# A change to a kernel

A Trainium2 kernel in Tile. Each change is traced through the code before it is run; then its result is given, and at the end why.

## The inputs

From the reference program:

~~~python
D_MODEL = 1024
BATCH = 1
SEQ = 512
DEPTH = 1
DEC_BATCH = 1
DEC_SEQ = 64
PAST_LEN = 1024
CHUNK = 64
EPS = 1e-6
D_FF = 4096
SSD_HEADS = 16
SSD_HEAD_DIM = 64
SSD_WIDTH = SSD_HEADS * SSD_HEAD_DIM
SSD_GROUPS = 4
SSD_STATE = 128
SSD_CONV = 4
SSD_CONV_DIM = SSD_WIDTH + 2 * SSD_GROUPS * SSD_STATE
ATT_HEADS = 8
ATT_HEAD_DIM = 64
ATT_WIDTH = ATT_HEADS * ATT_HEAD_DIM
ATT_LEFT_CHUNKS = 8
ATT_PAST = ATT_LEFT_CHUNKS * CHUNK
REL_CLIP = 128
MLSTM_HEADS = 4
MLSTM_HEAD_DIM = 128
MLSTM_WIDTH = MLSTM_HEADS * MLSTM_HEAD_DIM
IN_SIZES = (SSD_WIDTH, SSD_CONV_DIM, SSD_HEADS,
            ATT_WIDTH, ATT_WIDTH, ATT_WIDTH,
            MLSTM_WIDTH, MLSTM_WIDTH, MLSTM_WIDTH, MLSTM_WIDTH, MLSTM_HEADS, MLSTM_HEADS,
            3 * D_MODEL)
IN_DIM = sum(IN_SIZES)
kernel_name = "hybrid_streaming_ssd_band_mlstm_step"
~~~

The reference program's inputs, by name, type and shape:

~~~text
x_prompt: float32 [1, 512, 1024]
x_sample: float32 [1, 64, 1024]
cache_attn_k: float32 [1, 1, 512, 8, 64]
cache_attn_v: float32 [1, 1, 512, 8, 64]
state_ssd: float32 [1, 1, 16, 64, 128]
state_ssd_conv: float32 [1, 1, 3, 2048]
state_mlstm_c: float32 [1, 1, 4, 128, 128]
state_mlstm_n: float32 [1, 1, 4, 128]
state_mlstm_m: float32 [1, 1, 4]
norm_ffn1: float32 [1, 1024]
w_ffn1_in: float32 [1, 1024, 8192]
w_ffn1_out: float32 [1, 4096, 1024]
norm_mix: float32 [1, 1024]
w_in: float32 [1, 1024, 9752]
ssd_conv_w: float32 [1, 4, 2048]
ssd_conv_b: float32 [1, 2048]
ssd_dt_bias: float32 [1, 16]
ssd_a_log: float32 [1, 16]
ssd_d: float32 [1, 16]
ssd_norm: float32 [1, 1024]
attn_rel_bias: float32 [1, 257, 8]
mlstm_gate_bias: float32 [1, 8]
mlstm_norm: float32 [1, 512]
w_proj_ssd: float32 [1, 1024, 1024]
w_proj_attn: float32 [1, 512, 1024]
w_proj_mlstm: float32 [1, 512, 1024]
w_out: float32 [1, 1024, 1024]
norm_ffn2: float32 [1, 1024]
w_ffn2_in: float32 [1, 1024, 8192]
w_ffn2_out: float32 [1, 4096, 1024]
final_norm: float32 [1024]
~~~

## The kernel

This version passes the check below. Parts that the changes do not touch are left out, as marked.

~~~python
from collections import deque
from contextlib import ExitStack, contextmanager, nullcontext
from functools import partial
import numpy as np
import concourse.bass as bass
import concourse.tile as tile
from concourse import mybir
from concourse.masks import make_identity
F32 = mybir.dt.float32
F32R = mybir.dt.float32r
AF = mybir.ActivationFunctionType
ALU = mybir.AluOpType
AX = mybir.AxisListType
T = 576
TP = 512
HALVES = ((0, 256), (256, 320))
CH = [(0, 128), (128, 128), (256, 128), (384, 128), (512, 64)]
NB = 51
NS = 123
FH = 288
NPLAIN = 4
BUFS = {"g": 9, "t": 5, "P": 4, "Q": 2, "bias": 2}
FBUFS = {"P": 5, "g": 5, "s": 3}
WBUFS = {"wr": 5, "wx": 4, "wy": 2, "ph": 6, "pl": 6}
PBUFS = {"s": 2, "x": 2, "v": 1}
NWARM = 14
AHEAD = 5
EVAC = 300
NGATES = {10: 0, 11: 4}
STAY = (8, 9, 10, 11)
ORDER = [(c[0], int(c[1])) for c in "a0 a1 m0 s0 a2 a3 s1 m1 s2 m2 s3 m3".split()]
TC = {"schedule_with_timeline_sim": True}
C_G1, C_GM, C_GS, C_G2, C_GF = 0, 8, 16, 24, 32
C_D = 40
C_CW = 48
C_CB = 112
C_ML = 128
C_GB = 132
C_AL = 183
C_M0 = 134
C_CS = 135
C_N = 203
O_Z, O_X, O_B, O_C, O_DT = 0, 1024, 2048, 2560, 3072
O_AQ, O_AK, O_AV = 3088, 3600, 4112
O_MQ, O_MK, O_MV, O_MO, O_MI, O_MF = 4624, 5136, 5648, 6160, 6672, 6676
O_GS, O_GA, O_GM = 6680, 7704, 8728
class Rows(list):
    def __getitem__(self, at):
        p, k, t = at
        return super().__getitem__(k)[p, t]
class Hybrid:
    def __init__(self, ctx, tc, I, O):
        self.tc, self.nc, self.I, self.O = tc, tc.nc, I, O
        self.op = None
        self.stay = {}
        self.plan = []
        self.splan = []
        self.ahead = {}
        self.pin = {}
        self.b_i = 0
        self.jobs, self.gap, self.side = deque(), 0, iter(())
        nc = self.nc
        self.const = ctx.enter_context(tc.tile_pool(name="const", bufs=1))
        self.dram = ctx.enter_context(tc.tile_pool(name="scr", bufs=1, space=bass.MemoryType.DRAM))
        c = self.const
        self.R1 = c.tile([128, 8, T], F32, name="R1")
        self.rs = c.tile([128, T], F32, name="rs")
        self.small = ctx.enter_context(tc.tile_pool(name="small", bufs=8, reuse_waits="tile"))
        self.wt = ctx.enter_context(tc.tile_pool(name="wt", bufs=1, reuse_waits="tile"))
        self.xs = self.dram.tile([128, 8, T], F32, name="xs")
        self.ys = [self.dram.tile([128, T], F32, name=f"ys{i}") for i in range(16)]
        self.gs = [self.dram.tile([128, T], F32, name=f"gs{i}") for i in range(24)]
        self.scr = self.dram.tile([24, T], F32, name="scr_rows")
    @contextmanager
    def pools(self, name, **which):
        with ExitStack() as s:
            for n, kw in which.items():
                kw = kw or {}
                setattr(self, n, s.enter_context(self.tc.tile_pool(name=name + n, bufs=1, reuse_waits="tile", **kw)))
            yield
    PS = dict(space=bass.MemoryType.PSUM)
    def operand_tiles(self, pool):
        TG, ops = {}, {}
        for group in ((self.T_X1,), (self.T_X4,), (self.T_X3, self.T_A11), (self.T_A22,), (self.T_A21, self.T_X2)):
            n = len(group)
            hl = [pool.tile([128, n, 4, FH], F32R, name=f"T{p}{n}{group[0]}") for p in "HL"]
            TG[group[0]] = hl
            for i, t in enumerate(group):
                ops[t] = [v[:, i, :, :] for v in hl]
        return TG, ops
    def pair_of(self, pool, shape, names):
        return [pool.tile(shape, F32R, name=n) for n in names]
    @contextmanager
    def ffn_phase(self, name):
        with self.wide(name), self.pools(name, tp=None, wp=None):
            self.mixer = False
            self.TG, self.T = self.operand_tiles(self.tp)
            self.hidden = ExitStack()
            self.hidden_tiles(name)
            yield
            self.hidden.close()
    @contextmanager
    def wide(self, name):
        with self.pools(name, acc=self.PS, psp=self.PS):
            self.pbufs = {"x": 2}
            self.banks, self.bank_i = 6, 0
            yield
    def hidden_tiles(self, name):
        self.hidden.close()
        self.hidden.enter_context(self.pools(name, yp=dict(side="right"), qp=dict(side="right")))
        self.sqp = self.qp, {"na": 1, "sq": 2}
        self.YH, self.YL = self.pair_of(self.yp, [128, 8, T], ("YH", "YL"))
    def t(self, tag, shape=(128, T)):
        pool = self.gp if tag == "g" else self.fp
        return pool.tile(list(shape), F32, name=tag, tag=tag, bufs=BUFS[tag])
    def P(self, shape=(128, T)):
        pool, bufs = (self.fp, BUFS["P"]) if self.mixer else (self.wp, FBUFS["P"])
        return pool.tile(list(shape), F32, name="P", tag="P", bufs=bufs)
    def Q(self, shape=(128, 5, 128)):
        return self.fp.tile(list(shape), F32, name="Q", tag="Q", bufs=BUFS["Q"])
    def unit(self, shape, tag, bufs):
        return self.fp.tile(list(shape), F32, name=tag, tag=tag, bufs=bufs)
    def b(self, step, r0):
        i = 2 + self.b_i % 2 * 3
        self.b_i += 1
        self.nc.scalar.dma_start(self.R1[:, i:i + 2, :], self.rows(r0, 128, step))
        return [self.R1[:, i + j, :] for j in range(3)]
    def bank(self):
        i = self.bank_i % self.banks
        self.bank_i += 1
        return self.acc.tile([128, 512], F32, name="acc", tag=f"acc{i}", bufs=1)
    def half_bank(self, i):
        return self.acc.tile([128, 512], F32, name="acc", tag=f"acc{i}", bufs=1)[:, :FH]
    def ps(self, tag):
        return self.psp.tile([128, 512], F32, name="ps_" + tag, tag=tag, bufs=self.pbufs[tag])
    def squares(self, tag):
        pool, bufs = self.sqp
        if pool is self.op:
            return self.op.tile([128, T], F32, name=bufs[tag], tag=bufs[tag], bufs=2)[:, :320]
        if pool is self.wp:
            o = self.ring("wr") if tag == "na" else pool.tile([128, T], F32, name="g", tag="g", bufs=FBUFS["g"])
            return o[:, :320]
        return pool.tile([128, 320], F32, name=tag, tag=tag, bufs=bufs[tag])
    def sm(self):
        return self.small.tile([128, 8], F32, name="sm", tag="sm")
    def setup(self):
        nc, c = self.nc, self.const
        self.cst = c.tile([128, C_N], F32, name="cst")
        self.ones = c.tile([128, 128], F32, name="ones")
        nc.gpsimd.memset(self.ones, 1.0)
        self.mhalf = c.tile([128, 1], F32, name="mhalf")
# ... lines 152 to 154 left out
        for _ in range(NWARM):
            nc.tensor.matmul(warm[:, :128], self.ones, self.ones, start=True, stop=True)
        self.ident = c.tile([128, 128], F32, name="ident")
        make_identity(nc, self.ident)
        self.mask = c.tile([128, 128], F32, name="mask")
        nc.gpsimd.affine_select(out=self.mask, in_=self.ones, compare_op=ALU.is_ge, fill=0.0,
                                base=0, pattern=[[1, 128]], channel_multiplier=-1)
        self.zero = c.tile([128, 3], F32, name="zero")
        nc.gpsimd.memset(self.zero, 0.0)
    def weights(self, desc):
        nc = self.nc
        if desc in self.ahead:
            return self.ahead.pop(desc)
        i = len(self.plan)
        self.plan.append(desc)
        out = []
        for c in range(0, 1024, 512):
            w = self.ring("wr")
            nc.sync.dma_start(w, self.I["wblk"][i][:, c:c + 512])
            out.append(self.parts(w))
        return out
    def ring(self, tag, dt=F32, shape=(128, 512)):
        pool = self.gp if tag == "wy" else self.wt
        return pool.tile(list(shape), dt, name=tag, tag=tag, bufs=WBUFS[tag])
    def parts(self, src):
        n = src.shape[1]
        return self.split(src, self.ring("ph", F32R)[:, :n], self.ring("pl", F32R)[:, :n])
    def col(self, name, n0):
        return (name, 0, 1024, n0, 128), [(0, 128, 8)]
    def matmuls(self, ps, h, parts, c0, step, nk, xh, xl, k0):
        nc = self.nc
        a, n = HALVES[h]
        for k in range(nk):
            o = k * step + c0
            hi, lo = parts[o // 512]
            wsl = slice(o % 512, o % 512 + 128)
            for i, (wt, xx) in enumerate(((hi, xh), (hi, xl), (lo, xh))):
                nc.tensor.matmul(ps[:, :n], wt[:, wsl], xx[:, k0 + k, a:a + n],
                                 start=(k == 0 and i == 0), stop=(k == nk - 1 and i == 2))
    def gemm(self, tiles, xh, xl, k0=0, half_major=False, order=(0, 1)):
# ... lines 195 to 207 left out
        for desc, outs in tiles:
            wt = self.weights(desc)
            for c0, evac in outs:
                for h in range(2):
# ... lines 212 to 214 left out
                    evac(h, ps[:, :n], slice(a, a + n))
    def split(self, src, hi, lo):
        self.nc.scalar.copy(hi, src)
        self.nc.vector.tensor_tensor(lo, src, hi.bitcast(F32), op=ALU.subtract)
        return hi, lo
    def sumsq(self, x, k, h, acc, first=None):
        nc = self.nc
        a, n = HALVES[h]
        if first is True or first is None and k == 0:
            nc.scalar.activation(acc[:, :n], x[:, k, a:a + n], AF.Square)
            return
        sq = self.squares("sq")
        nc.scalar.activation(sq[:, :n], x[:, k, a:a + n], AF.Square)
        nc.vector.tensor_tensor(acc[:, :n], acc[:, :n], sq[:, :n], op=ALU.add)
    def rsqrt(self, r, src, m, scale, eps=1e-6):
        nc = self.nc
        first = nc.vector.tensor_scalar(r[:, :m], src, scale, eps, op0=ALU.mult, op1=ALU.add)
        second = nc.gpsimd.tensor_tensor(r[:, :m], r[:, :m], self.mhalf.broadcast_to([128, m]), op=ALU.pow)
        return first.ins, second.ins
    def total(self, sqs, n, pt):
        for c in range((n + 127) // 128):
            L = min(128, n - c * 128)
            for i, sq in enumerate(sqs):
                last = self.nc.tensor.matmul(pt[:L, c:c + 1], sq[:, c * 128:c * 128 + L], self.ones[:, 0:1],
                                             start=(i == 0), stop=(i == len(sqs) - 1))
        return last.ins
    def spread(self, pt, n):
        nc = self.nc
        r = self.sm()
        m = n // 128
        first = self.rsqrt(r, pt[:, :m], m, 1.0 / 1024)
        if n % 128:
            nc.vector.tensor_scalar(r[:64, m:m + 1], pt[:64, m:m + 1], 1.0 / 1024, 1e-6, op0=ALU.mult, op1=ALU.add)
            nc.gpsimd.tensor_tensor(r[:64, m:m + 1], r[:64, m:m + 1], self.mhalf[:64], op=ALU.pow)
        ps = self.ps("x")
        for c in range((n + 127) // 128):
            L = min(128, n - c * 128)
            nc.tensor.matmul(ps[:, c * 128:c * 128 + L], r[:L, c:c + 1].broadcast_to([L, 128]), self.ident[:L, :L],
                             start=True, stop=True)
        return ps, first
    def scaled(self, x, g0, hi, lo, k, sl, tile=False):
        nc = self.nc
        g = self.cst[:, g0 + k:g0 + k + 1]
        x = x if tile else x[:, k, sl]
        nc.scalar.activation(hi[:, k, sl], x, AF.Copy, scale=g)
        nc.vector.scalar_tensor_tensor(lo[:, k, sl], x, g, hi[:, k, sl].bitcast(F32),
                                       op0=ALU.mult, op1=ALU.subtract)
    def norm(self, x, g0, hi, lo):
        nc = self.nc
        with self.tc.high_priority(offset=1500):
            for h, (a, n) in enumerate(HALVES):
                sl = slice(a, a + n)
                acc = self.squares("na")
                for k in range(8):
                    self.scaled(x, g0, hi, lo, k, sl)
                    self.sumsq(x, k, h, acc)
                pt = self.ps("x")
                self.total([acc], n, pt)
                nc.scalar.copy(self.rs[:, sl], self.spread(pt, n)[0][:, :n])
    def norm_first(self, x, g0, hi, lo, pin):
        nc, tc = self.nc, self.tc
        after = []
        for h, (a, n) in enumerate(HALVES):
            sl = slice(a, a + n)
            sq = self.s0.tile([128, 8, n], F32, name="sq0", tag=f"sq{h}")
            pt = self.ps("x")
            with ExitStack() as order:
                for i in after:
                    order.enter_context(tc.issue_after(i))
                for k in range(8):
                    self.scaled(x, g0, hi, lo, k, sl)
                    nc.gpsimd.tensor_tensor(sq[:, k, :], x[:, k, sl], x[:, k, sl], op=ALU.mult)
                    if k:
                        nc.vector.tensor_tensor(sq[:, 0, :], sq[:, 0, :], sq[:, k, :], op=ALU.add)
                with tc.high_priority(offset=1500):
                    last = self.total([sq[:, 0, :]], n, pt)
                    if h == 0:
                        self.pin[pin] = last
                    ps, after = self.spread(pt, n)
                    nc.scalar.copy(self.rs[:, sl], ps[:, :n])
    def norm_out(self, x, g0, out):
        nc = self.nc
        with self.tc.high_priority(offset=1500):
            for h in (1, 0):
                a, n = HALVES[h]
                sl = slice(a, a + n)
                acc = self.squares("na")
                pt = self.ps("x")
                for k in range(8):
                    if h == 0 and k == 7:
                        sq = self.squares("sq")
                        nc.scalar.activation(sq[:, :n], x[:, k, sl], AF.Square)
                        self.total([acc, sq], n, pt)
                    else:
                        self.sumsq(x, k, h, acc)
                    nc.scalar.activation(x[:, k, sl], x[:, k, sl], AF.Copy, scale=self.cst[:, g0 + k:g0 + k + 1])
                if h:
                    self.total([acc], n, pt)
                    ps, _ = self.spread(pt, n)
                    rb = self.rs[:, :320]
                    nc.scalar.copy(rb, ps[:, :n])
                else:
                    r = self.sm()
                    self.rsqrt(r, pt[:, :2], 2, 1.0 / 1024)
        tr = [self.bank() for _ in range(4)]
        for k in range(8):
            for c in range(2):
                nc.tensor.transpose(tr[2 * c + k // 4][:, (k % 4) * 128:(k % 4 + 1) * 128],
                                    x[:, k, c * 128:(c + 1) * 128], self.ident)
        for i in range(4):
            o = self.ring("wr")
            if i % 2:
                nc.vector.tensor_scalar(o, tr[i], r[:, i // 2:i // 2 + 1], None, op0=ALU.mult)
            else:
                nc.scalar.activation(o, tr[i], AF.Copy, scale=r[:, i // 2:i // 2 + 1])
            eng = nc.sync if i % 2 else nc.scalar
            eng.dma_start(out[0][i // 2 * 128:(i // 2 + 1) * 128, i % 2 * 512:(i % 2 + 1) * 512], o)
        a, n = HALVES[1]
        sl = slice(a, a + n)
        for k in range(8):
            eng = nc.gpsimd if k % 2 else nc.vector
            eng.tensor_tensor(x[:, k, sl], x[:, k, sl], rb, op=ALU.mult)
            if k % 4 == 3:
                nc.sync.dma_start(out[1].rearrange("(k p) t -> p k t", p=128)[:, k - 3:k + 1, :], x[:, k - 3:k + 1, sl])
    def operands(self, x, g0, kk):
        nc = self.nc
        put = lambda src, t: self.split(src, *(v[:, :, kk, :] for v in self.TG[t]))
        buf = lambda tag: self.op.tile([128, 2, FH], F32, name=tag, tag=tag, bufs=2)
        b1, b2 = buf("xk"), buf("xk")
        for xk, k in ((b1, kk), (b2, kk + 4)):
            nc.vector.scalar_tensor_tensor(xk.rearrange("p h t -> p (h t)"), x[:, k, :],
                                           self.cst[:, g0 + k:g0 + k + 1], self.rs, op0=ALU.mult, op1=ALU.mult)
        put(b1[:, 0:1, :], self.T_X4)
        put(b2[:, 1:2, :], self.T_X1)
        d1 = buf("xd")
        nc.vector.tensor_tensor(d1, b1, b2[:, 1:2, :].broadcast_to([128, 2, FH]), op=ALU.subtract)
        put(d1, self.T_X3)
        d2 = buf("xd")
        nc.vector.tensor_tensor(d2[:, 0, :], b1[:, 1, :], b1[:, 0, :], op=ALU.subtract)
        nc.vector.tensor_tensor(d2[:, 1, :], b2[:, 0, :], b1[:, 0, :], op=ALU.subtract)
        put(d2, self.T_A21)
        d3 = buf("xd")[:, 0:1, :]
        nc.vector.tensor_tensor(d3, b2[:, 1:2, :], b2[:, 0:1, :], op=ALU.subtract)
        put(d3, self.T_A22)
    T_X3, T_A11, T_A21, T_X2, T_A22, T_X4, T_X1 = range(7)
    def fetch_sums(self, desc):
        nc = self.nc
        i = len(self.splan)
        self.splan.append(desc)
        w = desc[4] * 128
        src = self.I["sblk"][i].rearrange("p (q c) -> p q c", q=4)[:, :, :w]
        x12 = self.ring("wx", shape=(128, 2, 512))[:, :, :w]
        nc.sync.dma_start(x12, src[:, 0:2, :])
        return {"x12": x12, "src": src}, lambda: nc.gpsimd.dma_start(x12, src[:, 1:3, :], accum_op=ALU.add)
    def fetch(self, raw):
        for q in (2, 3, 0) if self.mixer else (0, 2, 3):
            raw[q] = self.ring("wr")[:, :raw["src"].shape[2]]
            self.nc.sync.dma_start(raw[q], raw["src"][:, q, :])
    def operand(self, raw, t):
        x12 = raw["x12"]
        add = lambda o, one, two: self.nc.gpsimd.tensor_tensor(o, one, two, op=ALU.add)
        if not self.mixer:
            if t in (self.T_X3, self.T_X4):
                add(x12[:, 0, :], x12[:, 0, :], raw[2 if t == self.T_X3 else 3])
            x3 = x4 = x12[:, 0, :]
        else:
            if t in (self.T_X3, self.T_X4) and "x3" not in raw:
                raw["x3"], raw["x4"] = self.ring("wy"), self.ring("wy")
                add(raw["x3"], x12[:, 0, :], raw[2])
                add(raw["x4"], raw["x3"], raw[3])
            x3, x4 = raw.get("x3"), raw.get("x4")
        return self.parts({self.T_X1: x12[:, 0, :], self.T_X2: x12[:, 1, :], self.T_X3: x3, self.T_X4: x4,
                           self.T_A11: raw[0], self.T_A22: raw[2], self.T_A21: raw[3]}[t])
    def stream(self, seq, order, banks):
        uses = [(n - d, t) for n in range(len(seq) + 1) for d, t in order if 0 <= n - d < len(seq)]
        raw, ops, st, begin = {}, {}, {}, {}
        def make(n, t):
            for m in range(n, min(n + 3, len(seq))):
                if m not in raw:
                    raw[m], begin[m] = self.fetch_sums(seq[m][0])
                if m in begin and (m < n + 2 or t == self.T_X3):
                    begin.pop(m)()
                if m < n + 2 and 0 not in raw[m]:
                    self.fetch(raw[m])
            ops[n, t] = self.operand(raw[n], t)
        for i, (n, t) in enumerate(uses):
            for u in uses[(i + AHEAD if i else 0):i + AHEAD + 1]:
                make(*u)
            _, moving, on = seq[n]
            o = st.setdefault(n, {})
            first = t in (self.T_X1, self.T_X4, self.T_A11)
            if first:
                o[t] = self.half_bank(banks(n)[t])
            ps = o[{self.T_X4: self.T_X4, self.T_A21: self.T_X4, self.T_A11: self.T_A11}.get(t, self.T_X1)]
            self.product(ps, ops.pop((n, t)), moving[t], first)
            with nullcontext() if self.mixer else self.tc.high_priority(offset=EVAC):
                on(t, ps)
            if t == self.T_X2:
                del raw[n], st[n]
    def pairs(self, seq):
        nc = self.nc
        order = ((0, self.T_X1), (0, self.T_A11), (1, self.T_A22), (0, self.T_X4), (0, self.T_X3), (1, self.T_X2),
                 (0, self.T_A21))
        H = (slice(0, FH), slice(FH, T))
        def tmp(ps, scale):
            o = self.gp.tile([128, FH], F32, name="uv", tag="uv", bufs=4)
            with self.tc.high_priority(offset=EVAC):
                nc.scalar.activation(o, ps, AF.Copy, scale=scale)
            return o
        def emit(ps, scale, other=None, op=None):
            def go(dst, a=0, b=FH, func=None):
                with self.tc.high_priority(offset=EVAC):
                    if other is None:
                        nc.scalar.activation(dst, ps[:, a:b], func or AF.Copy, scale=scale)
                        return
                    nc.vector.scalar_tensor_tensor(dst, ps[:, a:b], scale, other[:, a:b], op0=ALU.mult, op1=op)
                if func:
                    nc.scalar.activation(dst, dst, func)
            return go
        def pair(tiles, done):
            ((name, c1), s1, put1), ((_, c2), s2, put2) = tiles
            o = {}
            def on(t, ps):
                if t == self.T_X1:
                    o["v"] = tmp(ps, s1)
                elif t == self.T_X4:
                    o["m6"] = tmp(ps, s2)
                elif t == self.T_A11:
                    put1(1, H[1], emit(ps, s1, o["v"], ALU.add))
                elif t == self.T_X3:
                    o["u"] = tmp(ps, s2)
                elif t == self.T_A21:
                    put2(1, H[1], emit(ps, s2, o["u"], ALU.subtract))
                elif t == self.T_A22:
                    put2(0, H[0], emit(ps, -s2, o["m6"], ALU.add))
                else:
                    put1(0, H[0], emit(ps, s1))
                    if done:
                        done()
            return (name, 0, c1, c2, 4), self.T, on
        self.stream([pair(*p) for p in seq], order, lambda n: {self.T_X1: n % 2, self.T_X4: 2, self.T_A11: 2})
    def tick(self):
        next(self.side, None)
        if self.gap:
            self.gap -= 1
        while not self.gap and self.jobs:
            gap = next(self.jobs[0], None)
            if gap is None:
                self.jobs.popleft()
            else:
                self.gap = gap
    def drain(self):
        for _ in self.side:
            pass
        for job in self.jobs:
            for _ in job:
                pass
        self.jobs.clear()
    def plain(self, tiles, half_major=False):
        def evac(scale, put):
            def go(h, ps, sl):
                def emit(dst, a=0, b=None, func=None):
                    b = ps.shape[1] if b is None else b
                    self.nc.vector.scalar_tensor_tensor(dst, ps[:, a:b], scale, self.rs[:, sl.start + a:sl.start + b],
                                                        op0=ALU.mult, op1=ALU.mult)
                    if func:
                        self.nc.scalar.activation(dst, dst, func)
                put(h, sl, emit)
            return go
        self.gemm([((name, 0, 1024, c, 128), [(0, evac(scale, put))]) for (name, c), scale, put in tiles],
                  self.XH, self.XL, half_major=half_major)
    def product(self, ps, ops, moving, start):
        self.tick()
        hi, lo = ops
        th, tl = moving
        nk = hi.shape[1] // 128
        for kk in range(nk):
            wsl = slice(kk * 128, (kk + 1) * 128)
            for i, (wt, xx) in enumerate(((hi, th), (hi, tl), (lo, th))):
                self.nc.tensor.matmul(ps, wt[:, wsl], xx[:, kk, :], start=(start and kk == 0 and i == 0),
                                      stop=(kk == nk - 1 and i == 2), skip_group_check=True)
    def swiglu(self, done):
        nc = self.nc
        s = {}
        def on(t, ps):
            if t == self.T_X1:
                s["g"] = self.wp.tile([128, 2, FH], F32, name="g", tag="g", bufs=FBUFS["g"])
                nc.scalar.copy(s["g"][:, 1, :], ps)
            elif t == self.T_A11:
                nc.vector.tensor_tensor(s["g"][:, 1, :], ps, s["g"][:, 1, :], op=ALU.add)
            elif t in (self.T_X3, self.T_X4):
                s[t] = self.P((128, FH))
                nc.scalar.copy(s[t], ps)
            elif t == self.T_A22:
                a = s[self.T_X4]
                nc.vector.tensor_tensor(a, a, ps, op=ALU.subtract)
                nc.scalar.activation(a, a, AF.Silu)
            elif t == self.T_A21:
                a = s[self.T_X3]
                nc.vector.tensor_tensor(a, ps, a, op=ALU.subtract)
                nc.scalar.activation(a, a, AF.Silu)
                nc.gpsimd.tensor_tensor(s["g"][:, 1, :], s["g"][:, 1, :], a, op=ALU.mult)
            else:
                nc.vector.tensor_tensor(s["g"][:, 0, :], ps, s[self.T_X4], op=ALU.mult)
                done(s["g"])
        return on
    def residual(self, x, m, done):
        parts = {self.T_X1: (0, 1, 0.5), self.T_A11: (0, 1, 0.5), self.T_X3: (1, 1, -0.5), self.T_X4: (1, 0, 0.5),
                 self.T_A22: (1, 0, -0.5), self.T_A21: (1, 1, 0.5), self.T_X2: (0, 0, 0.5)}
        def on(t, ps):
            e, h, scale = parts[t]
            o = x[:, 2 * m + e, h * FH:(h + 1) * FH]
            self.nc.vector.scalar_tensor_tensor(o, ps, scale, o, op0=ALU.mult, op1=ALU.add)
            if t == self.T_X2 and done:
                done()
        return on
    def hidden_operands(self, kk, b1, b2):
        nc = self.nc
        put = lambda src, t: self.split(src, *(v[:, kk, :] for v in self.T2[t]))
        sub = lambda o, one, two: nc.vector.tensor_tensor(o, one, two, op=ALU.subtract)
        (b11, b12), (b21, b22) = ((b[:, 0, :], b[:, 1, :]) for b in (b1, b2))
        put(b22, self.T_X1)
        yield 1
        for t, b in ((self.T_A11, b12), (self.T_X3, b11)):
            d = self.P((128, FH))
            sub(d, b, b22)
            put(d, t)
            yield 1
        put(b11, self.T_X4)
        yield 1
        for t, one, two in ((self.T_A22, b22, b21), (self.T_A21, b12, b11), (self.T_X2, b21, b11)):
            sub(one, one, two)
            put(one, t)
            yield 1
    def rest(self, k, h):
        return [v[:, 3, :] for v in self.T2[(self.T_X1, self.T_A11, self.T_X4, self.T_A22)[2 * k + h]]]
    def hidden_parts(self, k, g):
        for h in range(2):
            self.split(g[:, h, :], *self.rest(k, h))
            yield 1
    def ffn(self, x, g0, win, wout, name, last=(0, 1)):
        nc = self.nc
        rs = self.rs
        def evac_a(box):
            def go(h, ps, sl):
                s = self.op.tile([128, 320], F32, name="s", tag="s", bufs=FBUFS["s"])
                n = ps.shape[1]
                nc.vector.tensor_tensor(s[:, :n], ps, rs[:, sl], op=ALU.mult)
                nc.scalar.activation(s[:, :n], s[:, :n], AF.Silu)
                nc.gpsimd.tensor_tensor(s[:, :n], s[:, :n], rs[:, sl], op=ALU.mult)
                box[h] = s
            return go
        def evac_b(box):
            def go(h, ps, sl):
                n = ps.shape[1]
                if h == 0:
                    box["g"] = self.wp.tile([128, 2, FH], F32, name="g", tag="g", bufs=FBUFS["g"])
                g = box["g"].rearrange("p h t -> p (h t)")
                nc.vector.tensor_tensor(g[:, sl], ps, box[h][:, :n], op=ALU.mult)
            return go
        def evac_o(ot):
            def go(h, ps, sl):
                nc.vector.scalar_tensor_tensor(x[:, ot, sl], ps, 0.5, x[:, ot, sl], op0=ALU.mult, op1=ALU.add)
            return go
        def at(c, j):
            return (8 * c + (j if c == 3 and j > 5 else j % 2 * (3 if c == 3 else 4) + j // 2)) * 128
        boxes = [{} for _ in range(NPLAIN)]
        tiles = []
        for j, box in enumerate(boxes):
            tiles.append(((win, 0, 1024, at(0, j), 128), [(0, evac_a(box))]))
            tiles.append(((win, 0, 1024, 4096 + at(0, j), 128), [(0, evac_b(box))]))
        with self.pools(name, op=None):
            self.gemm(tiles[:3], self.YH, self.YL, half_major=True)
# ... lines 588 to 591 left out
        def second_tiles():
            self.hidden.close()
            self.hidden.enter_context(self.pools(name, yp=dict(side="right")))
            _, self.T2 = self.operand_tiles(self.yp)
        second_tiles()
        got, free = {}, [True]
        def flush():
            if not free[0]:
                return
            for c, j in sorted(got):
                if c == 3 and j > 5:
                    self.jobs.append(self.hidden_parts(j - 6, got.pop((c, j))))
                elif j % 2 == 0 and (c, j + 1) in got:
                    self.jobs.append(self.hidden_operands(j // 2, got.pop((c, j)), got.pop((c, j + 1))))
                    if j == 6:
                        free[0] = False
        def unit(c, j):
            def done(g):
                got[c, j] = g
                flush()
            return (win, 0, 4096 + at(c, j), at(c, j), 4), self.T, self.swiglu(done)
        def out(c, m):
            def done():
                free[0] = True
                flush()
            return ((wout, 1024 * c, 256 * m, 256 * m + 128, 3 if c == 3 else 4), self.T2,
                    self.residual(x, m, done if m == 3 else None))
        for j, box in enumerate(boxes):
            got[0, j] = box["g"]
        flush()
        seq = [unit(0, j) for j in range(NPLAIN, 8)]
        for c in range(1, 4):
            seq += [unit(c, j) for j in range(2)] + [out(c - 1, m) for m in range(4)] + [unit(c, j) for j in range(2, 8)]
        seq += [out(3, m) for m in range(4)]
        order = ((0, self.T_X1), (1, self.T_A22), (0, self.T_A11), (1, self.T_A21), (0, self.T_X3), (1, self.T_X2),
                 (0, self.T_X4))
        self.stream(seq, order, lambda n: {self.T_X1: n % 3, self.T_A11: 3, self.T_X4: 4 + n % 2})
        self.drain()
        wt = {}
        for n, halves in [(n, (0, 1)) for n in range(6)] + [(n, (h,)) for h in last for n in (6, 7)]:
            m = n // 4
            if m not in wt:
                wt[m] = self.weights((wout, 3840, 256, m * 512, 512))
            for h in halves:
                ps = self.bank()[:, :FH]
                for k, (hi, lo) in enumerate(wt[m]):
                    th, tl = self.rest(k, h)
                    wsl = slice(n % 4 * 128, n % 4 * 128 + 128)
                    for i, (w, t) in enumerate(((hi, th), (hi, tl), (lo, th))):
                        nc.tensor.matmul(ps, w[:, wsl], t, start=(k == 0 and i == 0), stop=(k == 1 and i == 2))
                evac_o(n)(h, ps, slice(h * FH, (h + 1) * FH))
        self.sqp = self.wp, None
    def gates(self, pre):
        nc, TM = self.nc, self.TM
        view = lambda i, w: self.R1[:, i, 0:5 * w].rearrange("p (c w) -> p c w", w=w)
        X, u, d, p, q = view(1, 24), view(2, 20), view(3, 20), view(4, 20), view(5, 20)
        nc.gpsimd.memset(X[64:128, 4, :], 0.0)
        ps = self.ps("x")
        for c, (a, n) in enumerate(CH):
            nc.tensor.transpose(ps[:n, c * 24:(c + 1) * 24], pre[0:24, a:a + n], self.ident[0:24, 0:24])
# ... lines 652 to 654 left out
        S = X[:, :, 0:20]
# ... lines 656 to 677 left out
        ps = self.ps("x")
# ... lines 679 to 685 left out
        ps, ps2 = self.ps("x"), self.ps("s")
# ... lines 687 to 694 left out
        ms = self.small.tile([128, 8], F32, name="ms", tag="ms", bufs=1)
# ... lines 696 to 711 left out
        mo = self.small.tile([128, 2], F32, name="mo", tag="mo", bufs=1)
# ... lines 713 to 718 left out
        ps = self.ps("x")
# ... lines 720 to 723 left out
    def rows(self, r0, n, step=0):
        return bass.AP(self.scr.tensor, self.scr.offset + r0 * T, [[0, n]] + [[step * T, 2]] * bool(step) + [[1, T]])
    def attn_gemm(self, i):
        nc = self.nc
        out, count = {}, {}
        def put(then):
            def go(h, sl, emit):
                if then not in out:
                    out[then] = self.t("g")
                emit(out[then][:, sl])
                count[then] = count.get(then, 0) + 1
                if count[then] == 2 and then != "q":
                    nc.sync.dma_start(self.O[then][i * 128:(i + 1) * 128, :], out[then])
            return go
        tiles = [(("w_in", O_AQ + i * 128), 0.125, put("q")),
                 (("w_in", O_AK + i * 128), 1.0, put("k")), (("w_in", O_AV + i * 128), 1.0, put("v"))]
        return tiles, out
    def tok_major(self, src, dst, c0=0, s0=512):
        nc = self.nc
        ps = self.ps("x")
        for c in range(4):
            nc.tensor.transpose(ps[:, c * 128:(c + 1) * 128], src[:, c * 128:(c + 1) * 128], self.ident)
        with self.tc.high_priority(offset=EVAC):
            nc.scalar.copy(dst[:, 0:4, c0:c0 + 128], ps.rearrange("p (c f) -> p c f", f=128))
        ps2 = self.ps("x")
        nc.tensor.transpose(ps2[0:64, 0:128], src[:, s0:s0 + 64], self.ident)
        with self.tc.high_priority(offset=EVAC):
            nc.vector.tensor_copy(dst[0:64, 4, c0:c0 + 128], ps2[0:64, 0:128])
    def attn(self, i, t):
        nc = self.nc
        q, kT, vT = t["q"], t["k"], t["v"]
        H = (slice(0, 64), slice(64, 128))
# ... lines 756 to 772 left out
        def scaled(P, nk, total):
            r = self.sm()
            nc.vector.reciprocal(r[:, 0:1], total)
            nc.scalar.activation(P[:, :nk], P[:, :nk], AF.Copy, scale=r[:, 0:1])
        def turned(P, nk):
            PT = self.Q()
            for k0 in range(0, nk, 512):
                pt = self.ps("x")
                n = min(512, nk - k0)
                L = min(n, 128)
# ... lines 783 to 824 left out
        for c in range(4):
            PT = [turned(P, 128 * (c + 1)) for P in Ps]
# ... lines 827 to 835 left out
        PT = turned(Ps[0], 576)
# ... lines 837 to 848 left out
        def put(key, func=None):
            def go(hf, sl, emit):
                if key not in out:
                    out[key] = self.t("g")
                emit(out[key][:, sl], func=func)
            return go
        tiles = [(("w_in", off + h * 128), sc, put(d, f))
                 for off, d, sc, f in ((O_MK, "k", 128 ** -0.5, None), (O_MV, "v", 1.0, None), (O_MQ, "q", 1.0, None),
                                       (O_MO, "o", 0.5, AF.Tanh))]
        return tiles, out
    def ml(self, h, t):
        nc = self.nc
        q, k, v, o = t["q"], t["k"], t["v"], t["o"]
        nmB, eiB, _ = self.b(4, 16 + h)
# ... lines 863 to 872 left out
        D = self.P()
# ... lines 874 to 895 left out
        C = None
        for c, (a, n) in enumerate(CH):
            if c == 4:
                C = C0
# ... lines 900 to 914 left out
            C = C2
# ... lines 916 to 978 left out
        def zed(j, col):
            return ("w_in", col), 1.0, lambda h, sl, emit: emit(self.R1[:, j, sl])
        tiles = [conv("B", 8 + g, O_B + g * 128), conv("C", 12 + g, O_C + g * 128),
                 conv("x0", 2 * g, O_X + g * 256), conv("x1", 2 * g + 1, O_X + g * 256 + 128),
                 zed(0, O_Z + g * 256), zed(1, O_Z + g * 256 + 128)]
        return tiles, out
    def ssd(self, g, t):
# ... lines 986 to 992 left out
        last = nc.scalar.activation(self.R1[:, 0, :], self.R1[:, 0, :], AF.Silu)
# ... lines 994 to 1000 left out
        ps = self.ps("s")
# ... lines 1002 to 1006 left out
        ps = self.ps("s")
# ... lines 1008 to 1013 left out
        for j in range(2):
# ... lines 1015 to 1078 left out
            D = self.cst[:, C_D + 2 * g + j:C_D + 2 * g + j + 1]
# ... lines 1080 to 1096 left out
            R = self.R1[:, j, :]
# ... lines 1098 to 1106 left out
    def ssd_norm(self):
        self.nc.sync.dma_start(self.O["co"], self.co)
        yield 2
        for (a, n), acc in zip(HALVES, self.ss):
            pt = self.ps("x")
            self.total([acc], n, pt)
            yield 1
            self.nc.scalar.copy(self.rs[:, a:a + n], self.spread(pt, n)[0][:, :n])
            yield 1
    def merge_gates(self, i):
        nc = self.nc
        def put(n):
            box = []
            def go(h, sl, emit):
                if not box:
                    box.append(self.t("g"))
                emit(box[0][:, sl], func=AF.Tanh)
                box.append(h)
                if n in STAY:
                    self.stay[n] = box[0]
                elif len(box) == 3:
                    nc.sync.dma_start(self.gs[n], box[0])
            return go
        return [(("w_in", O_GS + n * 128), 0.5, put(n)) for n in (2 * i, 2 * i + 1)]
    def merge(self):
        nc, tc = self.nc, self.tc
        def rows():
            return [Rows(self.mp.tile([128, T], F32R, name=f"Y{v}", tag=f"{v}{i}", bufs=1) for i in range(8)) for v in "HL"]
        ys = [self.mp.tile([128, T], F32, name="y", tag="y", bufs=4) for _ in range(4)]
        YH, YL = rows()
        merged = self.mp.tile([128, 8, T], F32, name="merged")
        ZH, ZL = [Rows(self.xp.tile([128, T], F32R, name=f"Z{v}{i}") for i in range(8)) for v in "HL"]
        def load(src, eng=nc.gpsimd):
            y = ys.pop() if ys else self.mp.tile([128, T], F32, name="y", tag="y", bufs=4)
            eng.dma_start(y, src)
            return y
        gates = deque((8 * b + n) for b in (1, 2, 0) for n in range(8))
        loaded = deque()
        def fill(n):
            while gates and len(loaded) < n:
                i = gates.popleft()
                if i in STAY:
                    y = self.stay[i]
                else:
                    y = self.t("g")
                    self.last = nc.gpsimd.dma_start(y, self.gs[i]).ins
                loaded.append((i, y))
        def put(n, branch):
            box = {}
            def go(h, ps, sl):
                if not box:
                    i, box["t"] = loaded.popleft()
                    assert i == 8 * branch + n
                    fill(5)
                t = box["t"][:, sl]
                o = merged[:, n, sl] if branch == 1 else t
                nc.vector.scalar_tensor_tensor(o, t, 1.0, ps, op0=ALU.add, op1=ALU.mult)
                if branch != 1:
                    nc.gpsimd.tensor_tensor(merged[:, n, sl], merged[:, n, sl], t, op=ALU.add)
            return go
        def heads(*which, eng=nc.gpsimd):
            for i in which:
                y = load(self.ys[i], eng)
                if i < 4:
                    self.split(y, YH[:, i, :], YL[:, i, :])
                else:
                    self.scaled(y, C_ML - 4, YH, YL, i, slice(0, T), tile=True)
        def half(branch, which):
            w = ("w_proj_attn", "w_proj_mlstm")[branch - 1]
            for m in which:
                self.gemm([((w, 0, 512, m * 256, 256), [(e * 128, put(2 * m + e, branch)) for e in range(2)])],
                          YH, YL, k0=4 * branch - 4)
        def ssd(which):
            for k in which:
                y = load(self.ys[8 + k])
                nc.vector.scalar_tensor_tensor(y, y, self.cst[:, C_GS + k:C_GS + k + 1], self.rs,
                                               op0=ALU.mult, op1=ALU.mult)
                self.split(y, ZH[:, k, :], ZL[:, k, :])
        with tc.high_priority(offset=1500):
# ... lines 1186 to 1196 left out
        tiles = [(("w_proj_ssd", 0, 1024, n * 128, 128), [(0, put(n, 0))]) for n in range(8)]
# ... lines 1198 to 1203 left out
        XH, XL = rows()
# ... lines 1205 to 1208 left out
        def res(n):
            def go(h, ps, sl):
                nc.vector.scalar_tensor_tensor(self.R1[:, n, sl], ps, 0.5, self.R1[:, n, sl], op0=ALU.mult, op1=ALU.add)
            return go
        tiles = [(("w_out", 0, 1024, n * 128, 128), [(0, res(n))]) for n in range(8)]
# ... lines 1214 to 1216 left out
    def run(self):
# ... lines 1218 to 1240 left out
        with self.pools("m", gp=dict(side="right")):
            with self.pools("m", tp=None):
                self.TG, self.T = self.operand_tiles(self.tp)
                self.co = self.gp.tile([128, 16, 6], F32, name="co")
                self.TM = self.gp.tile([128, 5, 128], F32, name="TM")
# ... lines 1246 to 1254 left out
    def branches(self, x):
# ... lines 1256 to 1269 left out
            def put_gate(h, sl, emit):
                emit(pre[:, sl])
                nc.vector.tensor_scalar(pre[:, sl], pre[:, sl], self.cst[:, C_GB:C_GB + 1], None, op0=ALU.add)
            self.plain([(("gate", 0), 1.0, put_gate)])
        with self.pools("m", acc=self.PS, psp=self.PS, fp=None):
            self.pbufs = PBUFS
            self.sqp = self.fp, {"sq": 2}
            na = self.fp.tile([128, T], F32, name="sumsq")
            self.ss = [na[:, a:a + n] for a, n in HALVES]
            def queue(n):
                self.jobs.append(units[ORDER[n][0]][1](ORDER[n][1], got[ORDER[n]][1]))
                if n == len(ORDER) - 1:
                    self.jobs.append(self.ssd_norm())
# ... lines 1283 to 1286 left out
            gates = iter((0, 1, 2, 3, 8, 9, 10, 11, 6, 7, 4, 5))
            for n in range(2, len(ORDER)):
                for u in ORDER[n:n + 2]:
                    if u not in got:
                        got[u] = units[u[0]][0](u[1])
                tiles = got[ORDER[n]][0]
                if len(tiles) % 2:
                    tiles = tiles + [got[ORDER[n + 1]][0].pop()]
                seq += [(tiles[j:j + 2], None) for j in range(0, len(tiles), 2)]
                seq[-1] = (seq[-1][0], partial(queue, n))
                seq += [(self.merge_gates(next(gates)), None) for _ in range(NGATES.get(n, 1))]
            self.pairs(seq)
            self.drain()
_INS = {"xT": (1024, T), "wblk": (NB, 128, 1024), "sblk": (NS, 128, 2048), "cst": (128, C_N), "bias": (128, 8, 256), "ckT": (512, 512),
        "cv": (512, 512), "s0": (128, 1024), "mc0": (4, 128, 129)}
_OUTS = {"y0": (256, 1024), "y1": (1024, T - 256), "k": (512, T), "v": (512, T), "s": (2, 128, 1024), "co": (128, 16, 6),
         "c": (2, 4, 128, 129), "m": (4, 2)}
def build(tc, I, O):
    with ExitStack() as ctx:
        k = Hybrid(ctx, tc, I, O)
        k.run()
    return k.plan, k.splan
def pack(plans, inp):
    plan, splan = plans
    a = {k: np.asarray(v) for k, v in inp.items()}
    f32 = np.float32
# ... lines 1313 to 1315 left out
                              "w_ffn2_in", "w_ffn2_out")}
    gate = np.zeros((1024, 128), f32)
    gate[:, 0:16] = w["w_in"][:, O_DT:O_DT + 16]
    gate[:, 16:20] = w["w_in"][:, O_MF:O_MF + 4]
    gate[:, 20:24] = w["w_in"][:, O_MI:O_MI + 4]
    w["gate"] = gate
    wb = np.empty((NB, 128, 1024), f32)
    for i, (n, r0, nr, c0, ncol) in enumerate(plan):
        blk = w[n][r0:r0 + nr, c0:c0 + ncol]
        wb[i] = blk.reshape(nr // 128, 128, ncol).transpose(1, 0, 2).reshape(128, 1024)
    out["wblk"] = wb
    sb = np.zeros((NS, 128, 4, 4, 128), f32)
    for i, (n, r0, c1, c2, nk) in enumerate(splan):
        r1 = r0 + nk * 128
        for q, (c, r) in enumerate(((c1, r0), (c1, r1), (c2, r1), (c2, r0))):
            sb[i, :, q, :nk] = w[n][r:r + nk * 128, c:c + 128].reshape(nk, 128, 128).transpose(1, 0, 2)
    out["sblk"] = sb.reshape(NS, 128, 2048)
    cst = np.zeros((128, C_N), f32)
    for c, n in ((C_G1, "norm_ffn1"), (C_GM, "norm_mix"), (C_GS, "ssd_norm"), (C_G2, "norm_ffn2")):
        cst[:, c:c + 8] = a[n][0].reshape(8, 128).T
    cst[:, C_GF:C_GF + 8] = a["final_norm"].reshape(8, 128).T
    cst[:, C_D:C_D + 8] = np.repeat(a["ssd_d"][0], 64).reshape(8, 128).T
    cst[:, C_CW:C_CW + 64] = a["ssd_conv_w"][0].reshape(4, 16, 128).transpose(2, 1, 0).reshape(128, 64)
    cst[:, C_CB:C_CB + 16] = a["ssd_conv_b"][0].reshape(16, 128).T
    cst[:, C_ML:C_ML + 4] = a["mlstm_norm"][0].reshape(4, 128).T
    cst[0:16, C_GB] = a["ssd_dt_bias"][0]
    cst[16:20, C_GB] = a["mlstm_gate_bias"][0, 4:]
    cst[20:24, C_GB] = a["mlstm_gate_bias"][0, :4]
    cst[:, C_AL:C_AL + 16] = a["ssd_a_log"][0]
    cst[0:4, C_M0] = a["state_mlstm_m"][0, 0]
    cst[:, C_CS:C_CS + 48] = a["state_ssd_conv"][0, 0].reshape(3, 16, 128).transpose(2, 1, 0).reshape(128, 48)
    out["cst"] = cst
    idx = np.minimum(np.arange(128)[:, None] - np.arange(256)[None, :] + 256, 256)
    tab = a["attn_rel_bias"][0]
    out["bias"] = np.ascontiguousarray(tab[idx.clip(0)].transpose(0, 2, 1))
    out["ckT"] = np.ascontiguousarray(a["cache_attn_k"][0, 0].reshape(512, 512).T)
    out["cv"] = np.ascontiguousarray(a["cache_attn_v"][0, 0].reshape(512, 512))
    out["s0"] = np.ascontiguousarray(a["state_ssd"][0, 0].reshape(1024, 128).T)
    out["mc0"] = np.ascontiguousarray(np.concatenate([a["state_mlstm_c"][0, 0], a["state_mlstm_n"][0, 0][:, :, None]], axis=2))
    return out
def unpack(r):
    y1, k, v = (np.ascontiguousarray(r[n].T) for n in ("y1", "k", "v"))
    y = np.concatenate([r["y0"], y1], axis=0)
    res = [y[:TP].reshape(1, TP, 1024), y[TP:].reshape(1, 64, 1024)]
    for i, sl in enumerate((slice(0, TP), slice(TP, T))):
        n = sl.stop - sl.start
        res += [k[sl].reshape(1, 1, n, 8, 64), v[sl].reshape(1, 1, n, 8, 64),
                r["s"][i].T.reshape(1, 1, 16, 64, 128),
                r["co"][:, :, 3 * i:3 * i + 3].transpose(2, 1, 0).reshape(1, 1, 3, 2048),
                r["c"][i, :, :, :128].reshape(1, 1, 4, 128, 128), r["c"][i, :, :, 128].reshape(1, 1, 4, 128),
                r["m"][:, i].reshape(1, 1, 4)]
    return tuple(np.ascontiguousarray(x) for x in res)
def kernel(**inputs):
    import concourse.bacc as bacc
    from concourse.bass_utils import run_bass_kernel_spmd
    nc = bacc.Bacc("TRN2", target_bir_lowering=False, num_devices=1, dynamic_dma_scratch_size=8192)
    I = {k: nc.dram_tensor("in_" + k, s, F32, kind="ExternalInput").ap() for k, s in _INS.items()}
    O = {k: nc.dram_tensor("out_" + k, s, F32, kind="ExternalOutput").ap() for k, s in _OUTS.items()}
    with tile.TileContext(nc, **TC) as tc:
        plan = build(tc, I, O)
    arrays = {"in_" + k: v for k, v in pack(plan, inputs).items()}
    r = run_bass_kernel_spmd(nc, [arrays], core_ids=[0]).results[0]
    return unpack({k: r["out_" + k] for k in _OUTS})
~~~

## The check

Each version is built for the chip and then run in the instruction-level simulator with its race detector on. The run must end, and the outputs must be finite and agree with the reference within bounds. A version can fail by a data race, a semaphore race, a deadlock, NaN or inf, wrong values, a read of memory that it has not written, or a refusal by the build. The simulator fills memory that was never written with NaN and refuses most reads of bytes that still belong to an earlier tile. Tile gives a tile its slot at its first write; tiles of one tag take their slots in the order in which the code first writes them, while other ready work may be reordered; a deadlock over slots is found when the kernel is built.

## Change 1, to the kernel above

~~~diff
--- before.py
+++ after.py
@@ -58,6 +58,7 @@
         self.ahead = {}
         self.pin = {}
         self.b_i = 0
+        self.then = None
         self.jobs, self.gap, self.side = deque(), 0, iter(())
         nc = self.nc
         self.const = ctx.enter_context(tc.tile_pool(name="const", bufs=1))
@@ -310,9 +311,7 @@
                     nc.scalar.activation(x[:, k, sl], x[:, k, sl], AF.Copy, scale=self.cst[:, g0 + k:g0 + k + 1])
                 if h:
                     self.total([acc], n, pt)
-                    ps, _ = self.spread(pt, n)
-                    rb = self.rs[:, :320]
-                    nc.scalar.copy(rb, ps[:, :n])
+                    rb = self.spread(pt, n)[0][:, :n]
                 else:
                     r = self.sm()
                     self.rsqrt(r, pt[:, :2], 2, 1.0 / 1024)
@@ -332,8 +331,7 @@
         a, n = HALVES[1]
         sl = slice(a, a + n)
         for k in range(8):
-            eng = nc.gpsimd if k % 2 else nc.vector
-            eng.tensor_tensor(x[:, k, sl], x[:, k, sl], rb, op=ALU.mult)
+            nc.vector.tensor_tensor(x[:, k, sl], x[:, k, sl], rb, op=ALU.mult)
             if k % 4 == 3:
                 nc.sync.dma_start(out[1].rearrange("(k p) t -> p k t", p=128)[:, k - 3:k + 1, :], x[:, k - 3:k + 1, sl])
     def operands(self, x, g0, kk):
@@ -411,6 +409,8 @@
                 on(t, ps)
             if t == self.T_X2:
                 del raw[n], st[n]
+            if self.then:
+                self.then = self.then()
     def pairs(self, seq):
         nc = self.nc
         order = ((0, self.T_X1), (0, self.T_A11), (1, self.T_A22), (0, self.T_X4), (0, self.T_X3), (1, self.T_X2),
@@ -601,7 +601,15 @@
             for c, j in sorted(got):
                 if c == 3 and j > 5:
                     self.jobs.append(self.hidden_parts(j - 6, got.pop((c, j))))
+                    for m in (2 * j - 12, 2 * j - 11):
+                        w = self.wp.tile([128, T], F32, name="g", tag="g", bufs=FBUFS["g"])[:, :512]
+                        if m % 2 == 0:
+                            self.plan.append((wout, 3840, 256, m * 256, 512))
+                        nc.sync.dma_start(w, self.I["wblk"][len(self.plan) - 1][:, m % 2 * 512:m % 2 * 512 + 512])
+                        raws.append(w)
                 elif j % 2 == 0 and (c, j + 1) in got:
+                    if c == 3:
+                        self.jobs.append(iter((2,)))
                     self.jobs.append(self.hidden_operands(j // 2, got.pop((c, j)), got.pop((c, j + 1))))
                     if j == 6:
                         free[0] = False
@@ -610,36 +618,38 @@
                 got[c, j] = g
                 flush()
             return (win, 0, 4096 + at(c, j), at(c, j), 4), self.T, self.swiglu(done)
-        def out(c, m):
+        raws = []
+        def rest(m, n):
+            hi, lo = self.parts(raws.pop(0))
+            banks = deque((n % 3, (n + 2) % 3, 3, 4 + n % 2))
+            for e, h in ((0, 0), (0, 1), (1, 0), (1, 1)) if m < 3 else [(e, h) for h in last for e in range(2)]:
+                ps = self.half_bank(banks.pop())
+                for k in range(2):
+                    th, tl = self.rest(k, h)
+                    wsl = slice(k * 256 + e * 128, k * 256 + e * 128 + 128)
+                    for i, (w, t) in enumerate(((hi, th), (hi, tl), (lo, th))):
+                        nc.tensor.matmul(ps, w[:, wsl], t, start=(k == 0 and i == 0), stop=(k == 1 and i == 2))
+                evac_o(2 * m + e)(h, ps, slice(h * FH, (h + 1) * FH))
+        def out(c, m, n=None):
             def done():
+                if c == 3:
+                    self.then = partial(rest, m, n)
+                    return
                 free[0] = True
                 flush()
             return ((wout, 1024 * c, 256 * m, 256 * m + 128, 3 if c == 3 else 4), self.T2,
-                    self.residual(x, m, done if m == 3 else None))
+                    self.residual(x, m, done if m == 3 or c == 3 else None))
         for j, box in enumerate(boxes):
             got[0, j] = box["g"]
         flush()
         seq = [unit(0, j) for j in range(NPLAIN, 8)]
         for c in range(1, 4):
             seq += [unit(c, j) for j in range(2)] + [out(c - 1, m) for m in range(4)] + [unit(c, j) for j in range(2, 8)]
-        seq += [out(3, m) for m in range(4)]
+        seq += [out(3, m, len(seq) + m) for m in range(4)]
         order = ((0, self.T_X1), (1, self.T_A22), (0, self.T_A11), (1, self.T_A21), (0, self.T_X3), (1, self.T_X2),
                  (0, self.T_X4))
         self.stream(seq, order, lambda n: {self.T_X1: n % 3, self.T_A11: 3, self.T_X4: 4 + n % 2})
         self.drain()
-        wt = {}
-        for n, halves in [(n, (0, 1)) for n in range(6)] + [(n, (h,)) for h in last for n in (6, 7)]:
-            m = n // 4
-            if m not in wt:
-                wt[m] = self.weights((wout, 3840, 256, m * 512, 512))
-            for h in halves:
-                ps = self.bank()[:, :FH]
-                for k, (hi, lo) in enumerate(wt[m]):
-                    th, tl = self.rest(k, h)
-                    wsl = slice(n % 4 * 128, n % 4 * 128 + 128)
-                    for i, (w, t) in enumerate(((hi, th), (hi, tl), (lo, th))):
-                        nc.tensor.matmul(ps, w[:, wsl], t, start=(k == 0 and i == 0), stop=(k == 1 and i == 2))
-                evac_o(n)(h, ps, slice(h * FH, (h + 1) * FH))
         self.sqp = self.wp, None
     def gates(self, pre):
         nc, TM = self.nc, self.TM
@@ -1322,6 +1332,9 @@
     wb = np.empty((NB, 128, 1024), f32)
     for i, (n, r0, nr, c0, ncol) in enumerate(plan):
         blk = w[n][r0:r0 + nr, c0:c0 + ncol]
+        if nr == 256:
+            wb[i] = blk.reshape(2, 128, 2, 256).transpose(1, 2, 0, 3).reshape(128, 1024)
+            continue
         wb[i] = blk.reshape(nr // 128, 128, ncol).transpose(1, 0, 2).reshape(128, 1024)
     out["wblk"] = wb
     sb = np.zeros((NS, 128, 4, 4, 128), f32)
~~~

### Trace

1. The diff, hunk by hunk.
- `__init__`: adds `self.then = None`.
- `norm_out`, first hunk: `rb` becomes the PSUM tile of `spread` (tag "x", `pbufs = {"x": 2}`); the copy into `self.rs` goes.
- `norm_out`, second hunk: all eight final multiplies run on VectorE and read `rb` from PSUM.
- `stream`: calls `self.then()` after a use.
- `flush`: for c == 3, j = 6, 7, two new [128, T] tiles of tag "g" in `wp` (bufs 5) per j, a DMA from `wblk`, a `plan` entry for even m; a gap job `iter((2,))` before `hidden_operands` for c == 3.
- `rest(m, n)`: splits a raw tile into "ph"/"pl", four groups in banks acc0 to acc5, evacuation into `x`.
- `out`, `seq`: `done` for every m of c == 3, n = stream index.
- The old tail block goes.
- `pack`: new layout for `nr == 256`.

2. PSUM tag "x" in `norm_out`. Order of tiles: h = 1 `pt` (A), `spread`'s `ps` (B), h = 0 `pt` (C). C needs A's slot, freed when `spread` has read A. B is held until the final multiplies. These read `x[:, k, 256:576]` and B only, and C does not need B's slot. `tr` uses `bank()`, tags acc. No fourth "x" tile is printed in the function, so two slots suffice. `tensor_tensor(x, x, rb)` has one PSUM input on VectorE, which the Trainium skill ("PSUM — Partial Sum Buffer") allows; GpSimd, which has no PSUM access, is gone from the loop. `spread` writes columns 0 to 319 on 128 partitions (128, 128, 64), exactly `[:, :n]`.

3. Plan count and layout. m takes 0, 1 (j = 6) and 2, 3 (j = 7); entries are appended at m = 0, 2 with c0 = 0, 512: two per `ffn`, the same number as the removed `wt[0]`, `wt[1]`, so NB = 51 holds. `len(self.plan) - 1` is read inside the same loop as the append. `pack` gives [p, column half, k, 256]; raw m holds output columns 256m to 256m+255 at `k * 256 + c`. `wsl = k*256 + e*128` selects row tile 2m+e, which matches `evac_o(2 * m + e)`. Which other descriptors have `nr == 256` depends on parts of `run` and `merge` that are left out; the printed ones have 512 or 1024.

4. Positions in the stream. `seq` has 4 + 3·12 = 40 entries before the tail, so unit(3, j) for j = 2..7 sits at 34..39 and out(3, m) at n = 40..43. Per step n the uses are (n,X1), (n-1,A22), (n,A11), (n-1,A21), (n,X3), (n-1,X2), (n,X4). The swiglu "g" tile of unit n is first written at (n,X1), and `done` runs at (n,X2), in step n+1.

5. Tag "g", five slots, in order of first write. Names: g36 = (3,4), g37 = (3,5), g38 = (3,6), g39 = (3,7).
- Step 38: g38 at the first use; at (37,X2) `flush` queues a gap and `hidden_operands(2, g36, g37)`.
- Step 39: g39 at the first use; at (38,X2) `flush` queues `hidden_parts(0, g38)` and writes w0, w1.
- Step 40: out(3,0) takes no "g"; at (39,X2) `flush` queues `hidden_parts(1, g39)` and writes w2, w3.
Sequence: g36, g37, g38, g39, w0, w1, w2, w3. Can a write wait on a slot whose release needs it? w0 is the fifth live tile. w1 needs g36 or g37 released, w2 the other, w3 needs g38. These are read by the hidden jobs, which write `T2` after the readers of out(2, m), all earlier, and take "P" tiles. None reads a w tile or a later `nc.sync` load: operands of (39,X2), made five uses earlier, have their loads traced at the makes for n = 37. The w tiles free at `rest`, and no further "g" tile follows in `ffn`. The chain has no cycle.

6. Timing of the jobs against readers of `T2`. The added gap delays the writes: does out(3,0) read `T2` too early? Ticks, one per `product`, counted for the pair queued at (37,X2), sixth use of step 38. Tick at (38,X4): `next` gives 2, gap = 2. (39,X1): gap 1. (38,A22): gap 0, the gap job is popped, `hidden_operands` emits X1 for kk = 2. Then one per tick: (39,A11) A11, (38,A21) X3, (39,X3) X4, (38,X2) A22, (39,X4) A21, (40,X1) X2. The tick precedes the matmuls, so X1, A11, X3, X4 are written before step 40 reads them, and A22, A21, X2 before step 41. Earlier pairs: queued in steps 34 (j = 0, 1, once `free` is true after out(2,3) at n = 33) and 36, each needing 9 ticks plus, with 14 between them, so no backlog forms.

7. `hidden_parts`. Tick (39,A22) in step 40 ends the previous job and emits parts(0) h = 0; (40,A11) h = 1; (39,A21) pops it. parts(1) is queued at (39,X2); ticks (40,X4) and (41,X1) emit h = 0 and h = 1. `rest(0, 40)` first runs after (40,X2), sixth use of step 41, so all four `self.rest(k, h)` slices, `v[:, 3, :]`, are written before it. out(3, m) has nk = 3 and reads kk 0..2 only; the last kk = 3 reader was out(2,3). `raws` holds w0..w3 in order by step 40, and four pops follow.

8. Banks in `rest(0, 40)`. `banks.pop()` yields 4 + 40 % 2 = 4, then 3, then 42 % 3 = 0, then 40 % 3 = 1. Open groups at that point: bank 1 (X1 group of 40) closed with X2; bank 4 (X4 group of 40) closed with (40,A21); bank 3 ((41,A11)) has a single product, evacuated; bank 0 belonged to n = 39, done. The open group of 41 is in bank 41 % 3 = 2, and the next use (41,X4) takes bank 5. Neither is in the list. For n = 41: 5, 3, 1, 2, with 42 open in bank 0. For n = 43: 5, 3, 0, 1, nothing open. Each `half_bank` is a fresh tile of a one-slot tag whose previous readers are already traced, and each group begins with `start=True`.

9. Rings "ph"/"pl", six slots. After use i, parts for uses i+1..i+5 are written and unconsumed: five. `self.parts(raws.pop(0))` is the sixth and takes the slot of use i, whose matmuls are traced before. The next make needs a slot: `rest`'s own, or use i+1's. `rest`'s matmuls need only banks of step 8 and `T2`. The ring is exactly full and still drains.

10. `self.then`. `rest` returns None, so the hook clears itself; `pairs` streams see None. Updates of `x`: `residual` and `evac_o` add into the same slices, all on VectorE under tile dependencies, and addition order matters only in rounding. At `rest(m)` rows 2m, 2m+1 get both halves; for m = 3 `last` covers both h. The removed block used six `bank()` calls' rotation; later `bank()` users start at another index with all acc tags free. It held no manual waits. No new tag or larger shape is added: `wp` "g" at [128, T] equals [128, 2, FH].

11. Weighing. No fault follows from the printed lines. The riskiest new access is the load of w1..w3 on the sync queue into the full "g" ring, together with the full "ph"/"pl" ring; it is closed by `self.jobs.append(self.hidden_parts(...))` and the earlier `hidden_operands` jobs, which free the slots without depending on those loads. A slot deadlock through the scheduler's order, or `sqp` use of "g" in parts left out, remains the main residual risk. The forecast is a pass.

Verdict before the run: it passes the check (chance of passing: 80 in 100).

### Result

The version passed the check.

## Why change 1 passed

A near version deadlocked:

~~~text
DeadlockException: Deadlock detected!
Tile wx_8039 (needed by I-8040, InstDMACopy from kernel.py::364) is waiting for a slot of tag 'wx' (without tag= or offset=, a tile's tag is its name) of pool 'wt' (bufs=4); all of that tag's slots are held by wx_6449, wx_6590, wx_6744, wx_8030.
Tile wr_6929 (needed by I-6930, InstDMACopy from kernel.py::617) is waiting for a slot of tag 'wr' (without tag= or offset=, a tile's tag is its name) of pool 'wt' (bufs=5); all of that tag's slots are held by wr_6740, wr_6742, wr_6862, wr_6864, wr_6866.
If the tiles on a line above must be live at the same time, raise bufs= for their tag or give some of them another tag.
[cut]
~~~

From that version to this one (the hunks that bear on the fault; 3 others are left out):

~~~diff
--- before.py
+++ after.py
@@ -597,9 +600,15 @@
                 return
             for c, j in sorted(got):
-                if c == 3:
-                    self.jobs.append(iter((2,)))
                 if c == 3 and j > 5:
                     self.jobs.append(self.hidden_parts(j - 6, got.pop((c, j))))
+                    for m in (2 * j - 12, 2 * j - 11):
+                        w = self.wp.tile([128, T], F32, name="g", tag="g", bufs=FBUFS["g"])[:, :512]
+                        if m % 2 == 0:
+                            self.plan.append((wout, 3840, 256, m * 256, 512))
+                        nc.sync.dma_start(w, self.I["wblk"][len(self.plan) - 1][:, m % 2 * 512:m % 2 * 512 + 512])
+                        raws.append(w)
                 elif j % 2 == 0 and (c, j + 1) in got:
+                    if c == 3:
+                        self.jobs.append(iter((2,)))
                     self.jobs.append(self.hidden_operands(j // 2, got.pop((c, j)), got.pop((c, j + 1))))
                     if j == 6:
@@ -610,11 +619,7 @@
                 flush()
             return (win, 0, 4096 + at(c, j), at(c, j), 4), self.T, self.swiglu(done)
+        raws = []
         def rest(m, n):
-            w = self.ring("wr")
-            if m % 2 == 0:
-                self.tail = len(self.plan)
-                self.plan.append((wout, 3840, 256, m * 256, 512))
-            nc.sync.dma_start(w, self.I["wblk"][self.tail][:, m % 2 * 512:m % 2 * 512 + 512])
-            hi, lo = self.parts(w)
+            hi, lo = self.parts(raws.pop(0))
             banks = deque((n % 3, (n + 2) % 3, 3, 4 + n % 2))
             for e, h in ((0, 0), (0, 1), (1, 0), (1, 1)) if m < 3 else [(e, h) for h in last for e in range(2)]:
~~~

The tightest place is the buffer for the four tail weight loads. The near version took it inside `rest` with `w = self.ring("wr")`, a ring of five slots.

At the first `rest`, after (40,X2), `make` has run five uses ahead, to (41,A21). `raw[42][2]` and `raw[42][3]` are still unread by their splits, and `fetch` has taken all three tiles of `raw[43]`: 2 + 3 = 5. The message agrees: wr_6929 waits on wr_6740, wr_6742, wr_6862, wr_6864, wr_6866, likely those five. They are released only by later `parts` calls, whose "ph"/"pl" tiles follow those of `self.parts(w)`. Tiles of one tag are first written in code order (the check's rule), so the cycle closes. The "wx" wait is likely downstream. In the passing kernel before the change, the tail's `self.weights` calls drew on "wr" only after `self.drain()`.

This version loads into `self.wp.tile([128, T], F32, name="g", tag="g", bufs=FBUFS["g"])`. After g36 to g39 the first load is the fifth tile; the other three take slots released by `hidden_operands` and `hidden_parts`, which read no loaded weight. `self.parts(raws.pop(0))` then needs one "ph"/"pl" slot beside five pending, of six. A chip run: not run.

The trace in hindsight. The forecast was right. Steps 5 and 9 decided it: the "g" slots are released by jobs that do not read the loads, and the "ph"/"pl" count is 5 + 1 = 6. The ticks of steps 6 and 7 and the banks of step 8 recount correctly.

Step 10 is false in "six `bank()` calls": the removed block made 16 calls (6·2 + 2·2) over six banks.

Step 3 left `nr == 256` in `run` and `merge` open, and step 11 left a slot deadlock and `sqp` use of "g" open; both rested on left-out lines or scheduling, and the pass settles them for this build. The trace never counted "wr", which this version does not draw on anew.

To carry over. When a load is moved into the middle of a prefetching stream, count the tiles of its tag that the lookahead holds at that exact use, and check that the instructions releasing a slot do not come after the new tile's consumers in another ring's write order.
